# Order of the latent-attention score matmuls on TensorE, and the split of the final layer norm's output rows between two engines

A Trainium2 kernel in raw Bass, reviewed for correctness before it was run.

## The reference

~~~python
import jax, jax.numpy as jnp
from jax import lax
import numpy as np
D_MODEL = 1024
BATCH = 1
SEQ = 256
DEPTH = 2
DEC_BATCH = 1
DEC_SEQ = 32
PAST_LEN = 128
CHUNK = 64
Q_BLOCK = 128
HEAD_DIM = 64
ROPE_THETA = 10000.0
N_HEADS_A = 4
N_KV_A = 2
WINDOW_A = 128
N_HEADS_B = 4
N_IDX_HEADS = 4
IDX_DIM = 64
TOPK_MAX = 256
N_HEADS_C = 4
N_HEADS_D = 4
Q_LORA = 256
KV_LORA = 128
NOPE_DIM = 64
ROPE_DIM = 32
V_DIM_D = 64
D_MIX = (N_HEADS_A + N_HEADS_B + N_HEADS_C) * HEAD_DIM + N_HEADS_D * V_DIM_D
D_FF = 2816
DN_ALPHA = (2 * DEPTH) ** 0.25
DN_BETA = (8 * DEPTH) ** -0.25
LN_EPS = 1e-5
RMS_EPS = 1e-6
IN_SPLITS = (
    N_HEADS_A * HEAD_DIM, N_KV_A * HEAD_DIM, N_KV_A * HEAD_DIM,
    N_HEADS_B * HEAD_DIM, HEAD_DIM, HEAD_DIM,
    N_IDX_HEADS * IDX_DIM, IDX_DIM, N_IDX_HEADS,
    N_HEADS_C * HEAD_DIM, N_HEADS_C * HEAD_DIM, N_HEADS_C * HEAD_DIM,
    Q_LORA, KV_LORA, ROPE_DIM,
)
D_IN = sum(IN_SPLITS)
kernel_name = 'hybrid_streaming_encoder_step'
def layer_norm(x, g, b):
    xf = x.astype(jnp.float32)
    mu = jnp.mean(xf, -1, keepdims=True)
    var = jnp.mean(jnp.square(xf - mu), -1, keepdims=True)
    return ((xf - mu) * lax.rsqrt(var + LN_EPS) * g + b).astype(x.dtype)
def rms_norm(x, g):
    xf = x.astype(jnp.float32)
    return (xf * lax.rsqrt(jnp.mean(xf * xf, -1, keepdims=True) + RMS_EPS) * g).astype(x.dtype)
def rope(x, pos):
    half = x.shape[-1] // 2
    inv = jnp.power(ROPE_THETA, -jnp.arange(half, dtype=jnp.float32) / half)
    ang = pos.astype(jnp.float32)[:, None] * inv[None, :]
    cos = jnp.cos(ang)[:, None, :]
    sin = jnp.sin(ang)[:, None, :]
    x1 = x[..., :half].astype(jnp.float32)
    x2 = x[..., half:].astype(jnp.float32)
    return jnp.concatenate([x1 * cos - x2 * sin, x2 * cos + x1 * sin], -1).astype(x.dtype)
def swiglu(x, w_gate, w_up, w_down):
    return (jax.nn.silu(x @ w_gate) * (x @ w_up)) @ w_down
def chunk_visible(q_pos, k_pos):
    return (k_pos // CHUNK)[None, :] <= (q_pos // CHUNK)[:, None]
def sweep_query_blocks(fn, q_args, q_pos):
    S = q_pos.shape[0]
    if S <= Q_BLOCK:
        return fn(*q_args, q_pos)
    nb = S // Q_BLOCK
    def blocks(a):
        return jnp.swapaxes(a.reshape((a.shape[0], nb, Q_BLOCK) + a.shape[2:]), 0, 1)
    xs = (tuple(blocks(a) for a in q_args), q_pos.reshape(nb, Q_BLOCK))
    out = lax.map(lambda z: fn(*z[0], z[1]), xs)
    out = jnp.swapaxes(out, 0, 1)
    return out.reshape((out.shape[0], S) + out.shape[3:])
def project(h, pos, w_in, g_cq, g_ckv, w_uq):
    B, S, _ = h.shape
    offs = np.cumsum(IN_SPLITS)[:-1].tolist()
    (qa, ka, va, qb, kb, vb, qi, ki, wi, qc, kc, vc, cq, ckv, kr) = jnp.split(h @ w_in, offs, axis=-1)
    qd = (rms_norm(cq, g_cq) @ w_uq).reshape(B, S, N_HEADS_D, NOPE_DIM + ROPE_DIM)
    qd = jnp.concatenate([qd[..., :NOPE_DIM], rope(qd[..., NOPE_DIM:], pos)], -1)
    return dict(
        qa=rope(qa.reshape(B, S, N_HEADS_A, HEAD_DIM), pos),
        ka=rope(ka.reshape(B, S, N_KV_A, HEAD_DIM), pos),
        va=va.reshape(B, S, N_KV_A, HEAD_DIM),
        qb=rope(qb.reshape(B, S, N_HEADS_B, HEAD_DIM), pos),
        kb=rope(kb.reshape(B, S, 1, HEAD_DIM), pos).reshape(B, S, HEAD_DIM),
        vb=vb,
        qi=rope(qi.reshape(B, S, N_IDX_HEADS, IDX_DIM), pos),
        ki=rope(ki.reshape(B, S, 1, IDX_DIM), pos).reshape(B, S, IDX_DIM),
        wi=wi * (N_IDX_HEADS * IDX_DIM) ** -0.5,
        qc=qc.reshape(B, S, N_HEADS_C, HEAD_DIM),
        kc=kc.reshape(B, S, N_HEADS_C, HEAD_DIM),
        vc=vc.reshape(B, S, N_HEADS_C, HEAD_DIM),
        qd=qd,
        ckv=rms_norm(ckv, g_ckv),
        kr=rope(kr.reshape(B, S, 1, ROPE_DIM), pos).reshape(B, S, ROPE_DIM),
    )
def sink_attend(q, k, v, sinks, mask):
    kv, g = q.shape[-3], q.shape[-2]
    s = jnp.einsum('...tkgd,...skd->...kgts', q, k).astype(jnp.float32) * HEAD_DIM ** -0.5
    if mask is not None:
        s = jnp.where(mask, s, -jnp.inf)
    sink = sinks.astype(jnp.float32).reshape(kv, g, 1, 1)
    m = jnp.maximum(jnp.max(s, -1, keepdims=True), sink)
    p = jnp.exp(s - m)
    p = p / (jnp.sum(p, -1, keepdims=True) + jnp.exp(sink - m))
    return jnp.einsum('...kgts,...skd->...tkgd', p.astype(v.dtype), v)
def swa_banded(q, k, v, sinks):
    B, S, H, D = q.shape
    nb, W, G = S // CHUNK, WINDOW_A // CHUNK, N_HEADS_A // N_KV_A
    qb = q.reshape(B, nb, CHUNK, N_KV_A, G, D)
    def band(x):
        xb = x.reshape(B, nb, CHUNK, N_KV_A, D)
        xp = jnp.pad(xb, ((0, 0), (W, 0), (0, 0), (0, 0), (0, 0)))
        return jnp.concatenate([xp[:, j:j + nb] for j in range(W + 1)], axis=2)
    src = jnp.arange(nb)[:, None] - W + jnp.arange(W + 1)[None, :]
    valid = jnp.repeat(src >= 0, CHUNK, axis=1)
    o = sink_attend(qb, band(k), band(v), sinks, valid[:, None, None, None, :])
    return o.reshape(B, S, H * D)
def dsa_block(q, qi, w, q_pos, k, v, ki, k_pos, topk):
    logits = jnp.einsum('bthd,bsd->bths', qi, ki)
    score = jnp.einsum('bths,bth->bts', jax.nn.relu(logits), w).astype(jnp.float32)
    score = jnp.where(chunk_visible(q_pos, k_pos), score, -jnp.inf)
    top_val, sel = lax.top_k(score, topk)
    valid = jnp.isfinite(top_val)
    gather = jax.vmap(lambda a, i: a[i])
    kg = gather(k, sel)
    vg = gather(v, sel)
    s = jnp.einsum('bthd,btkd->bhtk', q, kg).astype(jnp.float32) * HEAD_DIM ** -0.5
    s = jnp.where(valid[:, None], s, -jnp.inf)
    p = jax.nn.softmax(s, axis=-1)
    return jnp.einsum('bhtk,btkd->bthd', p.astype(vg.dtype), vg)
def sb_block(q, q_pos, k, v, k_pos):
    z = jnp.einsum('bthd,bshd->bhts', q, k).astype(jnp.float32) * HEAD_DIM ** -0.5
    causal = k_pos[None, :] < q_pos[:, None]
    log_beta = jax.nn.log_sigmoid(z)
    log_keep = jnp.where(causal, jax.nn.log_sigmoid(-z), 0.0)
    between = lax.cumsum(log_keep, axis=3, reverse=True) - log_keep
    a = jnp.where(causal, jnp.exp(log_beta + between), 0.0)
    return jnp.einsum('bhts,bshd->bthd', a.astype(v.dtype), v)
def mla_keys(ckv, kr, w_ukv):
    B, L, _ = ckv.shape
    kv = (ckv @ w_ukv).reshape(B, L, N_HEADS_D, NOPE_DIM + V_DIM_D)
    k = jnp.concatenate([kv[..., :NOPE_DIM],
                         jnp.broadcast_to(kr[:, :, None, :], (B, L, N_HEADS_D, ROPE_DIM))], -1)
    return k, kv[..., NOPE_DIM:]
def chunk_causal_attend(q, q_pos, k, v, k_pos):
    s = jnp.einsum('bthd,bshd->bhts', q, k).astype(jnp.float32) * (NOPE_DIM + ROPE_DIM) ** -0.5
    s = jnp.where(chunk_visible(q_pos, k_pos), s, -jnp.inf)
    p = jax.nn.softmax(s, axis=-1)
    return jnp.einsum('bhts,bshd->bthd', p.astype(v.dtype), v)
def mix_prompt(h, w_in, sinks, g_cq, g_ckv, w_uq, w_ukv, w_o):
    B, S, _ = h.shape
    pos = jnp.arange(S, dtype=jnp.int32)
    p = project(h, pos, w_in, g_cq, g_ckv, w_uq)
    o_a = swa_banded(p['qa'], p['ka'], p['va'], sinks)
    topk = min(TOPK_MAX, S // 4)
    o_b = sweep_query_blocks(
        lambda q, qi, w, qp: dsa_block(q, qi, w, qp, p['kb'], p['vb'], p['ki'], pos, topk),
        (p['qb'], p['qi'], p['wi']), pos)
    o_c = sweep_query_blocks(lambda q, qp: sb_block(q, qp, p['kc'], p['vc'], pos), (p['qc'],), pos)
    k_d, v_d = mla_keys(p['ckv'], p['kr'], w_ukv)
    o_d = sweep_query_blocks(lambda q, qp: chunk_causal_attend(q, qp, k_d, v_d, pos), (p['qd'],), pos)
    o = jnp.concatenate([o_a, o_b.reshape(B, S, -1), o_c.reshape(B, S, -1), o_d.reshape(B, S, -1)], -1) @ w_o
    state = (p['ka'][:, -WINDOW_A:], p['va'][:, -WINDOW_A:], p['kb'], p['vb'], p['ki'],
             p['kc'], p['vc'], p['ckv'], p['kr'])
    return o, state
def mix_step(h, caches, w_in, sinks, g_cq, g_ckv, w_uq, w_ukv, w_o):
    (c_ak, c_av, c_bk, c_bv, c_bi, c_ck, c_cv, c_dl, c_dr) = caches
    B, T, _ = h.shape
    P = c_bk.shape[1]
    pos = P + jnp.arange(T, dtype=jnp.int32)
    k_pos = jnp.arange(P + T, dtype=jnp.int32)
    p = project(h, pos, w_in, g_cq, g_ckv, w_uq)
    ka = jnp.concatenate([c_ak, p['ka']], 1)
    va = jnp.concatenate([c_av, p['va']], 1)
    qa = p['qa'].reshape(B, T, N_KV_A, N_HEADS_A // N_KV_A, HEAD_DIM)
    o_a = sink_attend(qa, ka, va, sinks, None).reshape(B, T, -1)
    kb = jnp.concatenate([c_bk, p['kb']], 1)
    vb = jnp.concatenate([c_bv, p['vb']], 1)
    ki = jnp.concatenate([c_bi, p['ki']], 1)
    topk = min(TOPK_MAX, (P + T) // 4)
    o_b = dsa_block(p['qb'], p['qi'], p['wi'], pos, kb, vb, ki, k_pos, topk)
    kc = jnp.concatenate([c_ck, p['kc']], 1)
    vc = jnp.concatenate([c_cv, p['vc']], 1)
    o_c = sb_block(p['qc'], pos, kc, vc, k_pos)
    k_d, v_d = mla_keys(jnp.concatenate([c_dl, p['ckv']], 1), jnp.concatenate([c_dr, p['kr']], 1), w_ukv)
    o_d = chunk_causal_attend(p['qd'], pos, k_d, v_d, k_pos)
    o = jnp.concatenate([o_a, o_b.reshape(B, T, -1), o_c.reshape(B, T, -1), o_d.reshape(B, T, -1)], -1) @ w_o
    state = (ka[:, -WINDOW_A:], va[:, -WINDOW_A:], p['kb'], p['vb'], p['ki'],
             p['kc'], p['vc'], p['ckv'], p['kr'])
    return o, state
def encoder_layer(h, mixer, ln_g, ln_b, f_gate, f_up, f_down):
    h = layer_norm(DN_ALPHA * h + 0.5 * swiglu(h, f_gate[0], f_up[0], f_down[0]), ln_g[0], ln_b[0])
    o, state = mixer(h)
    h = layer_norm(DN_ALPHA * h + o, ln_g[1], ln_b[1])
    h = layer_norm(DN_ALPHA * h + 0.5 * swiglu(h, f_gate[1], f_up[1], f_down[1]), ln_g[2], ln_b[2])
    return h, state
def setup_inputs(seed: int = 0) -> dict:
    key = jax.random.key(seed)
    ks = jax.random.split(key, 24)
    def nrm(k, shape, scale):
        return jax.random.normal(k, shape, jnp.float32) * scale
    win = min(WINDOW_A, PAST_LEN)
    return {
        'x_prompt': nrm(ks[0], (BATCH, SEQ, D_MODEL), 1.0),
        'x_sample': nrm(ks[1], (DEC_BATCH, DEC_SEQ, D_MODEL), 1.0),
        'cache_a_k': nrm(ks[2], (DEPTH, DEC_BATCH, win, N_KV_A, HEAD_DIM), 1.0),
        'cache_a_v': nrm(ks[3], (DEPTH, DEC_BATCH, win, N_KV_A, HEAD_DIM), 1.0),
        'cache_b_k': nrm(ks[4], (DEPTH, DEC_BATCH, PAST_LEN, HEAD_DIM), 1.0),
        'cache_b_v': nrm(ks[5], (DEPTH, DEC_BATCH, PAST_LEN, HEAD_DIM), 1.0),
        'cache_b_kidx': nrm(ks[6], (DEPTH, DEC_BATCH, PAST_LEN, IDX_DIM), 1.0),
        'cache_c_k': nrm(ks[7], (DEPTH, DEC_BATCH, PAST_LEN, N_HEADS_C, HEAD_DIM), 1.0),
        'cache_c_v': nrm(ks[8], (DEPTH, DEC_BATCH, PAST_LEN, N_HEADS_C, HEAD_DIM), 1.0),
        'cache_d_ckv': nrm(ks[9], (DEPTH, DEC_BATCH, PAST_LEN, KV_LORA), 1.0),
        'cache_d_krope': nrm(ks[10], (DEPTH, DEC_BATCH, PAST_LEN, ROPE_DIM), 1.0),
        'ln_g': 1.0 + nrm(ks[11], (DEPTH, 3, D_MODEL), 0.02),
        'ln_b': nrm(ks[12], (DEPTH, 3, D_MODEL), 0.02),
        'ffn_gate': nrm(ks[13], (DEPTH, 2, D_MODEL, D_FF), D_MODEL ** -0.5),
        'ffn_up': nrm(ks[14], (DEPTH, 2, D_MODEL, D_FF), D_MODEL ** -0.5),
        'ffn_down': nrm(ks[15], (DEPTH, 2, D_FF, D_MODEL), DN_BETA * D_FF ** -0.5),
        'w_in': nrm(ks[16], (DEPTH, D_MODEL, D_IN), D_MODEL ** -0.5),
        'attn_sinks': nrm(ks[17], (DEPTH, N_HEADS_A), 0.5),
        'g_cq': 1.0 + nrm(ks[18], (DEPTH, Q_LORA), 0.02),
        'g_ckv': 1.0 + nrm(ks[19], (DEPTH, KV_LORA), 0.02),
        'w_uq': nrm(ks[20], (DEPTH, Q_LORA, N_HEADS_D * (NOPE_DIM + ROPE_DIM)), Q_LORA ** -0.5),
        'w_ukv': nrm(ks[21], (DEPTH, KV_LORA, N_HEADS_D * (NOPE_DIM + V_DIM_D)), KV_LORA ** -0.5),
        'w_o': nrm(ks[22], (DEPTH, D_MIX, D_MODEL), DN_BETA * D_MIX ** -0.5),
    }
def reference(x_prompt, x_sample, cache_a_k, cache_a_v, cache_b_k, cache_b_v, cache_b_kidx,
              cache_c_k, cache_c_v, cache_d_ckv, cache_d_krope,
              ln_g, ln_b, ffn_gate, ffn_up, ffn_down, w_in, attn_sinks, g_cq, g_ckv, w_uq, w_ukv, w_o):
    hp, hs = x_prompt, x_sample
    states_p, states_s = [], []
    for l in range(DEPTH):
        mix_w = (w_in[l], attn_sinks[l], g_cq[l], g_ckv[l], w_uq[l], w_ukv[l], w_o[l])
        caches = (cache_a_k[l], cache_a_v[l], cache_b_k[l], cache_b_v[l], cache_b_kidx[l],
                  cache_c_k[l], cache_c_v[l], cache_d_ckv[l], cache_d_krope[l])
        norm_ffn = (ln_g[l], ln_b[l], ffn_gate[l], ffn_up[l], ffn_down[l])
        hp, st_p = encoder_layer(hp, lambda h: mix_prompt(h, *mix_w), *norm_ffn)
        hs, st_s = encoder_layer(hs, lambda h: mix_step(h, caches, *mix_w), *norm_ffn)
        states_p.append(st_p)
        states_s.append(st_s)
    (a_k_p, a_v_p, b_k_p, b_v_p, b_i_p, c_k_p, c_v_p, d_l_p, d_r_p) = [jnp.stack(z) for z in zip(*states_p)]
    (a_k_s, a_v_s, b_k_s, b_v_s, b_i_s, c_k_s, c_v_s, d_l_s, d_r_s) = [jnp.stack(z) for z in zip(*states_s)]
    return (hp, hs,
            a_k_p, a_v_p, b_k_p, b_v_p, b_i_p, c_k_p, c_v_p, d_l_p, d_r_p,
            a_k_s, a_v_s, b_k_s, b_v_s, b_i_s, c_k_s, c_v_s, d_l_s, d_r_s)
_drawn_inputs = setup_inputs
def setup_inputs(seed=0):
    import zlib
    import numpy as np
    out = dict(_drawn_inputs(seed))
    spreads = {}
    factors = {'cache_c_k': 4.801,
     'cache_d_krope': 3.36,
     'attn_sinks': 54.134,
     'g_cq': 8.0,
     'g_ckv': 2.867}
    for name, (base, spread) in spreads.items():
        noise = np.random.default_rng([zlib.crc32(name.encode()), seed]).standard_normal(out[name].shape)
        drawn = base * np.exp(spread * noise) if base else spread * noise
        out[name] = __import__('jax').numpy.asarray(drawn.astype(out[name].dtype))
    for name, factor in factors.items():
        out[name] = (out[name] * factor).astype(out[name].dtype)
    return out
~~~

## The kernel before

This version passed the check below.

Parts that the change does not touch are left out, as marked.

~~~python
from contextlib import ExitStack
import concourse.bass as bass
from concourse import mybir
ALU = mybir.AluOpType
ACT = mybir.ActivationFunctionType
F32 = mybir.dt.float32
F32R = mybir.dt.float32r
BF16 = mybir.dt.bfloat16
AX_X = mybir.AxisListType.X
P = 128
DEPTH = 2
D_MODEL, D_FF = 1024, 2816
SEQ, DEC, PAST = 256, 32, 128
TOK = SEQ + DEC
KEYS = TOK + PAST
SKEYS = PAST + DEC
KD = D_MODEL // P
KF = D_FF // P
HD = 64
Q_LORA, KV_LORA, ROPE_D = 256, 128, 32
V_A, V_B, V_C, W_I, V_R = 0, 128, 192, 448, 452
V_TOK = 484
STRIP = V_TOK // 4
TOPK_PROMPT, TOPK_SAMPLE = min(256, SEQ // 4), min(256, SKEYS // 4)
DN_ALPHA = (2 * DEPTH) ** 0.25
LN_EPS, RMS_EPS = 1e-5, 1e-6
HIDE = -1e30
TAKEN = -3e38
CH = 2048
GU_CHUNKS = KF
DOWN_SPLIT = (8, 8, 6)
DOWN_CHUNKS = 4 * len(DOWN_SPLIT)
FFN_CHUNKS = GU_CHUNKS + DOWN_CHUNKS
TM_CHUNKS, FM_CHUNKS = 2, 9
MIX_CHUNKS = TM_CHUNKS + FM_CHUNKS + 1
WO_CHUNKS = 4
FFN0_AT, MIX_AT = 0, FFN_CHUNKS
WO_AT = MIX_AT + MIX_CHUNKS
FFN1_AT = WO_AT + WO_CHUNKS
LAYER_CHUNKS = FFN1_AT + FFN_CHUNKS
TM_AT = MIX_AT + 2
POOL_LOW = tuple(range(WO_AT, FFN1_AT))
NRAW, NSPLIT = 3, 3
TURN, ALONE = 6, 4
TURNS = (GU_CHUNKS - ALONE) // TURN
assert TURNS * TURN + ALONE == GU_CHUNKS and TURN % NRAW == 0 and TURN % NSPLIT == 0
EARLY = (0, 1, 2, 3, 4)
EARLY_FFN, EARLY_MIX = 2, 2
BY_DVE = 3
ZW = SEQ + DEC + 2
# ... lines 51 to 66 left out
QI, QB, QA, QC = 0, 2, 4, 6
KI, KB, KA, CKV, KC, KR = 0, 1, 2, 3, 4, 6
FM_TILES = ((0, 1), (2, 3), (4, 5), (6, 7), (8, 9), (10, 11), (12,), (13,), (14,))
TILES, PAIRS = 15, 6
T_QI, T_KK, T_KA, T_KC, T_QC, T_QA, T_CQ, T_CKV, T_QB = 0, 2, 3, 4, 6, 8, 10, 12, 13
ROPES = ((T_QI, QI), (T_KK, None), (T_QA, QA), (T_QB, QB))
ROPED = 5
RUN = ("C", "A", "B", "D")
SOFT = ("A", "B", "D")
SCORES_AT = (2, 0, 4)
T_BANK = ((4, 5, 2, 3), (0, 1, 4, 5), (0, 1, 4, 5))
WO_ROW = {"A": 0, "B": 1, "C": 2, "D": 3}
D_SWAP = 3
TM_BANK = (2, 3, 6)
PV_BANK = (0, 4, 2, 0)
WO_PARTS = (("C", "A"), ("B", "D"))
SLOT = {"A": lambda h: h, "C": lambda h: h, "B": lambda h: 2 * (h % 2) + h // 2, "D": lambda h: 2 * (h % 2) + h // 2}
def tile_bank(t):
    return (0, 1, 4, 5, 7, 2)[t] if t < 6 else 7 - t % 2
def encoder_program(nc, weights, x_in, ln_gb, rms_g, sinks, k_cache, v_cache, tables, mats, masks, kr_tables,
                    out_y, out_k, out_ka, out_v, out_vs, out_va):
    ctx = ExitStack()
    with ctx:
# ... lines 90 to 167 left out
        ps = ctx.enter_context(nc.psum_tensor("ps", [P, 8, 512], F32))
# ... lines 169 to 174 left out
        m_blk0, m_a1, m_c1 = msk[:, 0:128], msk[:, 128:384], msk[:, 384:640]
        m_strict, id_bf = msk[:, 640:896], msk[:, 896:1024]
        rep_bf, _ = sb("rep_bf", [32, P], BF16, offset=max(ends))
        later_r, _ = sb("later_r", [P, P], F32R, offset=max(ends) + 256)
        def sem(name):
            return ctx.enter_context(nc.semaphore(name))
# ... lines 181 to 189 left out
        second_high, second_low = sem("second_high"), sem("second_low")
        high_ready = sem("high_ready")
        low_ready = sem("low_ready")
        chunk_used = sem("chunk_used")
        x_high_ready, x_low_ready = sem("x_high_ready"), sem("x_low_ready")
        h_ready = sem("h_ready")
        silu_ready, gated_ready = sem("silu_ready"), sem("gated_ready")
        hid_high_ready, hid_low_ready = sem("hid_high_ready"), sem("hid_low_ready")
        tile6_ready = sem("tile6_ready")
        z_ready = sem("z_ready")
        zsq_ready = sem("zsq_ready")
        zsq_added = sem("zsq_added")
        zsum_ready, zsqsum_ready = sem("zsum_ready"), sem("zsqsum_ready")
        all_squares_ready = sem("all_squares_ready")
        mean_ready, stat_ready = sem("mean_ready"), sem("stat_ready")
        zx_high_ready, zx_low_ready = sem("zx_high_ready"), sem("zx_low_ready")
        mean_copied = sem("mean_copied")
        columns_ready, half_low_ready = sem("columns_ready"), sem("half_low_ready")
        tokens_low_ready = sem("tokens_low_ready")
        tile_high_ready, tile_low_ready = sem("tile_high_ready"), sem("tile_low_ready")
        early_read, early_scaled = sem("early_read"), sem("early_scaled")
        msq_ready, var_ready = sem("msq_ready"), sem("var_ready")
        rstd_ready = sem("rstd_ready")
        centered, norm_ready = sem("centered"), sem("norm_ready")
        last_centered = sem("last_centered")
        values_copied = sem("values_copied")
        samples_read, rotary_copied = sem("samples_read"), sem("rotary_copied")
        half_ready, proj_copied = sem("half_ready"), sem("proj_copied")
        swapped, swap_read = sem("swapped"), sem("swap_read")
        rows_turned = [sem(f"rows_turned{r}") for r in range(4)]
        roped = sem("roped")
        squares_merged = sem("squares_merged")
        latent_squared, latent_summed = sem("latent_squared"), sem("latent_summed")
        latent_rstd_ready, latent_ready = sem("latent_rstd_ready"), sem("latent_ready")
        latent_high_ready, latent_low_ready = sem("latent_high_ready"), sem("latent_low_ready")
        d_projected = sem("d_projected")
        d_copied = sem("d_copied")
        logits_ready, relu_ready, scored = sem("logits_ready"), sem("relu_ready"), sem("scored")
        topk_done = sem("topk_done")
        scores_ready, max_ready, sink_ready = sem("scores_ready"), sem("max_ready"), sem("sink_ready")
        exp1_ready, exp_ready, probs_ready = sem("exp1_ready"), sem("exp_ready"), sem("probs_ready")
        transposed = sem("transposed")
        t_copied_act, t_copied_dve = sem("t_copied_act"), sem("t_copied_dve")
        c_scores_ready, c_log_ready = sem("c_scores_ready"), sem("c_log_ready")
        softplus_ready = sem("softplus_ready")
        c_high_ready, c_low_ready = sem("c_high_ready"), sem("c_low_ready")
        kr_roped, kr_projected, kr_copied, k_shared = sem("kr_roped"), sem("kr_projected"), sem("kr_copied"), sem("k_shared")
        c_sum_ready, c_weights_ready = sem("c_sum_ready"), sem("c_weights_ready")
        weighted_ready = sem("weighted_ready")
# ... lines 239 to 249 left out
        def down_bank(q):
            return (6, 4)[q % 2]
        def turned(r):
            return cq_x[:, :, :] if r == 1 else relu_l[:, 0:2 * TOK].rearrange("p (j t) -> p j t", j=2)
        def rotated_at(r):
# ... lines 255 to 287 left out
        def turn_blocks(eng, r):
            for b in range(4):
                other = b + 1 - 2 * (b % 2)
                eng.dma_start(turned(r)[32 * b:32 * b + 32], rope_x[32 * other:32 * other + 32, r % 2, :, :])\
                    .then_inc(rows_turned[r], 16)
        block = ctx.enter_context(nc.Block())
        @block.sync
        def _(sp):
            def load(l, local, m):
# ... lines 297 to 300 left out
                if c >= NRAW:
                    sp.wait_ge(low_ready, TURN * m + (c - NRAW + 1))
                if local in (TM_AT + NRAW, TM_AT + NRAW + 1):
                    sp.wait_ge(samples_read, 2 * l + local - TM_AT - NRAW + 1)
                sp.dma_start(raw[:, local % NRAW, 0:n], src).then_inc(raw_landed[c % NRAW], 16)
            def turn_rows(l, r):
                sp.wait_ge(proj_copied, TILES * l + rotated_at(r))
                if r == 2:
                    sp.wait_ge(scored, 3 * l + 1)
                if r == 3:
                    sp.wait_ge(roped, ROPED * l + 3)
                turn_blocks(sp, r)
            for pair in range(4):
                sp.dma_start(first_part(raw[:, 0, :], pair), first_part(weights[0, 0], pair)).then_inc(first_landed[pair], 16)
                sp.dma_start(hT[:, 2 * pair:2 * pair + 2, :], x_in[:, 2 * pair:2 * pair + 2, :]).then_inc(x_landed[pair], 16)
            for pair in range(4):
                sp.dma_start(first_part(raw[:, 1, :], pair), first_part(weights[0, 1], pair))\
                    .then_inc(second_landed[pair] if pair < 3 else raw_landed[1], 16)
            for l in range(DEPTH):
                local = 2 * int(l == 0)
                while local < LAYER_CHUNKS:
                    if local in (FFN0_AT + ALONE, FFN1_AT + ALONE):
                        with sp.Fori(0, TURNS) as m:
                            for u in range(TURN):
                                load(l, local + u, m)
                        local += TURNS * TURN
                    else:
                        if local == TM_AT + NRAW:
                            turn_rows(l, 1)
                        if local == WO_AT:
                            turn_rows(l, 2)
                        if local == WO_AT + 3:
                            turn_rows(l, 3)
                        load(l, local, 0)
                        local += 1
            for pair in range(4):
                sp.wait_ge(h_ready, KD * (3 * DEPTH - 1) + 2 * pair + 2)
                sp.dma_start(out_y[:, 2 * pair:2 * pair + 2, :], hT[:, 2 * pair:2 * pair + 2, :]).then_inc(y_stored, 16)
            sp.wait_ge(y_stored, 4 * 16)
        @block.gpsimd
        def _(pool):
            pool.wait_ge(raw_landed[1], 16)
            for dst, src in ((tab, tables), (mat, mats), (gb, ln_gb), (rg, rms_g), (snk, sinks), (kr_tab, kr_tables)):
                pool.dma_start(dst[:], src).then_inc(const_landed, 16)
            pool.dma_start(msk[:, 0:1024], masks[:, 0:1024]).then_inc(const_landed, 16)
            pool.dma_start(rep_bf[:, :], masks[0:32, 1024:1152]).then_inc(const_landed, 16)
            links = [0]
            def link(ins):
                links[0] += 1
                ins.then_inc(pool_link, 1)
                pool.wait_ge(pool_link, links[0])
            def square_sums(n):
                for q in (1, 2):
                    pool.wait_ge(zsq_ready, 5 * n + q + 1)
                    pool.tensor_tensor(zsqsum[:, :, :], zsqsum[:, :, :], zsq[:, :, :], ALU.add).then_inc(zsq_added, 1)
                    pool.wait_ge(zsq_added, squares_added(n, q))
                ins = pool.tensor_tensor(zsqsum[:, 0, :], zsqsum[:, 0, :], zsqsum[:, 1, :], ALU.add)
                if n % 3 == 1:
                    ins.then_inc(zsqsum_ready, 1)
                    return
                link(ins)
                pool.wait_ge(zsq_ready, 5 * n + 4)
                pool.tensor_tensor(zsqsum[:, 0, :], zsqsum[:, 0, :], zsq[:, 0, :], ALU.add).then_inc(zsqsum_ready, 1)
            def low(l, local):
                c = l * LAYER_CHUNKS + local
# ... lines 366 to 402 left out
        def _(pe):
# ... lines 404 to 519 left out
            def center_last():
                for j in range(BY_DVE, KD):
# ... lines 522 to 525 left out
                    pe.matmul(out, ident, minus_mean[:, :], start=False, stop=True, skip_group_check=True)\
                        .then_inc(last_centered, 1)
            def early_tile(n, k):
                c = next_chunks(n)
# ... lines 530 to 583 left out
            def scores(l, s, slots, hidden1, hidden0, samples):
# ... lines 585 to 597 left out
                for out, m in masked([(hidden1[0](b1 + g), hidden1[1]) for g in range(2)]):
                    mm = pe.matmul(out, id_bf, m, start=False, stop=True, skip_group_check=True)
                mm.then_inc(scores_ready, 1)
                for out, m in masked([(hidden0[0](b0 + g), hidden0[1]) for g in range(2)]):
                    mm = pe.matmul(out, id_bf, m, start=False, stop=True, skip_group_check=True)
                if SOFT[s] == "B":
                    pe.matmul(ps[:, b0, 256:416], rep_bf[:, :], hide_b[0:32, 384:544], start=False, stop=False,
                              skip_group_check=True)
                q, k = samples
                pe.matmul(ps[:, b0, 256:384], q, k[:, TOK:KEYS], start=False, stop=True, skip_group_check=True)
                mm = pe.matmul(ps[:, b0, 384:416], q, k[:, SEQ:TOK], start=False, stop=True, skip_group_check=True)
                mm.then_inc(scores_ready, 1)
            def scores_d():
                b1, b0 = SCORES_AT[2], SCORES_AT[2] + 2
                slots = [(i, g) for i in range(2) for g in range(2)]
                nope = [(qn[head(g), i, :], kn[head(g), i, :]) for i, g in slots]
                turned = [(qd_rot[32 * h:32 * h + 32, :], kT[32 * h:32 * h + 32, KR, :]) for h in (2 * i + g for i, g in slots)]
                def window_d(pairs, of):
                    for (i, g), (q, k) in zip(slots, pairs):
                        if i in of:
                            mm = pe.matmul(ps[:, b1 + g, 256 * i:256 * i + 256], q[:, 128:256], k[:, 0:256],
                                           start=(pairs is nope and i == 0), stop=(pairs is turned), skip_group_check=True)
                    return mm
                def first_d(pairs, of):
                    for (i, g), (q, k) in zip(slots, pairs):
                        if i in of:
                            mm = pe.matmul(ps[:, b0 + g, 128 * i:128 * i + 128], q[:, 0:128], k[:, 0:128],
                                           start=(pairs is nope and i == 0), stop=(pairs is turned), skip_group_check=True)
                    return mm
                window_d(nope, (0, 1))
                first_d(nope, (0, 1))
                window_d(turned, (0,))
                first_d(turned, (0,))
                for out, m in masked([(last_chunk(b1 + g), m_c1[:, 192:256]) for g in range(2)] +
                                     [(second_chunk(b0 + g), m_blk0[:, 64:128]) for g in range(2)]):
                    mm = pe.matmul(out, id_bf, m, start=False, stop=True, skip_group_check=True)
                link(mm)
                window_d(turned, (1,)).then_inc(scores_ready, 1)
                first_d(turned, (1,))
                for pairs, last in ((nope, False), (turned, True)):
                    for lo, hi, keys in ((256, 384, slice(TOK, KEYS)), (384, 416, slice(SEQ, TOK))):
                        for (i, g), (q, k) in zip(slots, pairs):
                            rows = 32 * (2 * g + i)
                            mm = pe.matmul(ps[rows:rows + 32, b0, lo:hi], q[:, SEQ:TOK], k[:, keys],
                                           start=False, stop=last, skip_group_check=True)
                mm.then_inc(scores_ready, 1)
            def bcast(m, n):
                return m.rearrange("p (o k) -> p o k", o=1).to_broadcast([P, n, m.shape[-1]])
            def transposes(l, s):
                pe.wait_ge(probs_ready, 3 * l + s + 1)
                pr = prob[:, s % 2, :]
                for g in range(4):
                    bank = T_BANK[s][g]
                    if SOFT[s] == "B" and g == 0:
                        pe.wait_ge(part_added, 4 * l + 1)
                    if SOFT[s] == "B" and g == 2:
                        pe.wait_ge(exp1_ready, 3 * l + 3)
                    if g < 3:
                        for h in range(4):
                            src = pr[:, 128 * h:128 * h + 128] if g == 0 else \
                                pr[:, 512 + 256 * h + 128 * (g - 1):512 + 256 * h + 128 * g]
# ... lines 659 to 721 left out
            ONE, OTHER, BOTH = range(0, 2), range(2, 4), range(0, 4)
# ... lines 723 to 765 left out
            def mixer(l):
# ... lines 767 to 800 left out
                def sample_tokens():
                    pe.wait_ge(h_ready, KD * event)
                    for k in range(KD):
                        w = chunk(TM_AT + k // 4)[0].rearrange("p (k n) -> p k n", k=4)[:, k % 4, :]
# ... lines 805 to 942 left out
        def _(act):
# ... lines 944 to 1002 left out
            def early_high(n, j):
                if n in EARLY:
                    act.activation(zx_high[:, j, 0:TOK], z[:, j, :], ACT.Copy,
                                   scale=gb[:, n // 3, n % 3, 0, j:j + 1]).then_inc(zx_high_ready, 1)
            def early_columns(n):
                return act.activation(zx_high[:, :, TOK:ZW].rearrange("p k c -> p c k"), gb[:, n // 3, n % 3, :, :], ACT.Copy)
            def square(n, q):
                act.wait_ge(z_ready, 5 * n + q + 1)
# ... lines 1011 to 1022 left out
                else:
# ... lines 1024 to 1040 left out
                    early_high(n, 2 * q + 1)
            def normed(n, first, end):
                for j in range(first, end):
                    act.wait_ge(norm_ready, KD * n + j + 1)
                    act.activation(hT[:, j, :], z[:, j, :], ACT.Identity,
                                   bias=gb[:, n // 3, n % 3, 1, j:j + 1]).then_inc(h_ready, 1)
            def norm(n):
                l, which = n // 3, n % 3
                act.wait_ge(mean_ready, n + 1)
                act.activation(msq[:, :], stat_banks(n)[0], ACT.Square, scale=1.0 / D_MODEL).then_inc(msq_ready, 1)
                act.activation(minus_mean[:, :], stat_banks(n)[0], ACT.Copy, scale=-1.0 / D_MODEL).then_inc(mean_copied, 1)
                if n in EARLY:
                    high_until(next_chunks(n) + NSPLIT)
                act.wait_ge(var_ready, n + 1)
                link(act.activation(rstd[:, :], var[:, :], ACT.Ln))
                act.activation(rstd[:, :], rstd[:, :], ACT.Exp, scale=-0.5).then_inc(rstd_ready, 1)
                if n < 3 * DEPTH - 1:
                    for j in range(1, KD):
                        act.wait_ge(norm_ready, KD * n + j + 1)
                        act.activation(x_high[:, j, :], z[:, j, :], ACT.Identity,
                                       bias=gb[:, l, which, 1, j:j + 1]).then_inc(x_high_ready, 1)
                        if which > 0 and j == 4:
                            act.preload_act_table_set("silu_and_others")
                        if j == (3 if which == 0 else 6):
                            high_until(next_chunks(n) + NSPLIT + 1)
                    high_until(next_chunks(n) + NSPLIT + (n in EARLY))
                normed(n, 0, KD if which > 0 else 4)
                if n in EARLY and which > 0:
                    high_until(next_chunks(n) + NSPLIT + 2)
            def softmax(l, s, scale):
                b1, b0 = SCORES_AT[s], SCORES_AT[s] + 2
                pr, neg, total = prob[:, s % 2, :], neg_m[:, s % 2, :], sums[:, s % 2, :]
                act.wait_ge(max_ready, 2 * (3 * l + s) + 1)
                for h in range(4):
                    ins = act.activation(pr[:, 512 + 256 * h:768 + 256 * h], ps[:, b1 + h // 2, 256 * (h % 2):256 * (h % 2) + 256],
                                         ACT.Exp, bias=neg[:, h:h + 1], scale=scale, accum_out=total[:, h:h + 1])
                ins.then_inc(exp1_ready, 1)
                act.wait_ge(max_ready, 2 * (3 * l + s + 1))
                for h in range(4):
                    act.activation(pr[:, 128 * h:128 * h + 128], ps[:, b0 + h // 2, 128 * (h % 2):128 * (h % 2) + 128],
                                   ACT.Exp, bias=neg[:, 4 + h:5 + h], scale=scale, accum_out=total[:, 4 + h:5 + h])
                if s == 0:
                    act.wait_ge(sink_ready, l + 1)
                    act.activation(sink_e[:, :], top_s[:, :], ACT.Exp)
                act.activation(pr[:, 1536:1696], ps[:, b0, 256:416], ACT.Exp, bias=neg[:, 8:9], scale=scale,
                               accum_out=total[:, 8:9]).then_inc(exp_ready, 1)
            def copy_t(l, s):
                for g in ((0, 1, 2) if s == 0 else (0, 2)):
                    act.wait_ge(transposed, 4 * (3 * l + s) + g + 1)
                    if g == 0 and s > 0:
                        act.wait_ge(weighted_ready, 4 * l + s + 1)
# ... lines 1092 to 1100 left out
            def mixer(l):
# ... lines 1102 to 1128 left out
                high_until(base + 5)
                act.wait_ge(h_ready, KD * 3 * l + 4)
                act.wait_ge(x_low_ready, KD * (3 * l + 2))
                to_rope(1, 0)
                to_rope(1, 1)
                act.wait_ge(early_scaled, early_before(3 * l) + 1)
                for j in range(2):
                    act.activation(rope_x[:, 0, j, :], silu_g[:, j, :], ACT.Identity,
                                   bias=shift[:, j, 1:2]).then_inc(proj_copied, 1)
                normed(3 * l, 4, KD)
                act.wait_ge(chunk_used, base + 4)
                for b in (1, 0):
# ... lines 1141 to 1228 left out
            for pair in range(4):
# ... lines 1230 to 1233 left out
                for j in (2 * pair, 2 * pair + 1):
                    act.activation(x_high[:, j, :], hT[:, j, :], ACT.Copy).then_inc(x_high_ready, 1)
            for pair in range(4):
                act.wait_ge(second_landed[pair] if pair < 3 else raw_landed[1], 16)
# ... lines 1238 to 1247 left out
        def _(dve):
# ... lines 1249 to 1285 left out
            def ffn(l, i):
# ... lines 1287 to 1304 left out
                def early_gate():
# ... lines 1306 to 1320 left out
                    dve.scalar_tensor_tensor(out=gated[:, 0, :], in0=gated[:, 0, :], scalar=shift[:, 1, 1:2],
                                             in1=silu_g[:, 0, :], op0=ALU.add, op1=ALU.mult).then_inc(gated_ready, 1)
                for t in range(ALONE):
                    if f > 0 and t == 0:
# ... lines 1325 to 1339 left out
            def residual(n, q, used, after):
# ... lines 1341 to 1347 left out
                for tiles in ((2 * q, 2),) if q < 3 else ((6, 1), (7, 1)):
# ... lines 1349 to 1354 left out
                    if n % 3 == 1:
                        dve.tensor_tensor(zt, zt, out, ALU.add).then_inc(z_ready, 1)
                    else:
                        dve.scalar_tensor_tensor(out=zt, in0=hT[:, at_:at_ + count, :], scalar=DN_ALPHA,
                                                 in1=out, op0=ALU.mult, op1=ALU.add).then_inc(z_ready, 1)
                    if at_ == 6:
                        dve.wait_ge(z_ready, 5 * n + 4)
# ... lines 1362 to 1366 left out
                    if at_ == 7 and sums_whole(n):
                        dve.wait_ge(z_ready, 5 * (n + 1))
                        dve.tensor_tensor(zsum[:, 0, :], zsum[:, 0, :], z[:, 7, :], ALU.add).then_inc(zsum_ready, 1)
                        dve.wait_ge(zsqsum_ready, n + 1)
                        dve.wait_ge(zsq_ready, 5 * (n + 1))
# ... lines 1372 to 1384 left out
                dve.wait_ge(z_ready, 5 * n + q + 1)
                link(dve.tensor_tensor(zsum[:, :, :], z[:, 0:2, :] if q == 1 else zsum[:, :, :], zq, ALU.add))
                if q == 2:
                    link(dve.tensor_tensor(zsum[:, 0, :], zsum[:, 0, :], zsum[:, 1, :], ALU.add))
                if n % 3 != 1:
                    early_low(n, q)
            def early_columns(n):
                dve.tensor_tensor(zx_low[:, :, TOK:ZW].rearrange("p k c -> p c k"), gb[:, n // 3, n % 3, :, :],
                                  zx_high[:, :, TOK:ZW].rearrange("p k c -> p c k").bitcast(F32), ALU.subtract)
            def early_low(n, q):
                if n not in EARLY:
                    return
                l, which = n // 3, n % 3
                if n == q == 0:
                    dve.wait_ge(const_landed, 8 * 16)
                if q == 0 and which != 1:
                    dve.wait_ge(zx_high_ready, KD * early_before(n) + 1)
                    early_columns(n)
                for j in (2 * q, 2 * q + 1):
                    dve.wait_ge(zx_high_ready, KD * early_before(n) + j + 1)
                    dve.scalar_tensor_tensor(out=zx_low[:, j, 0:TOK], in0=z[:, j, :], scalar=gb[:, l, which, 0, j:j + 1],
                                             in1=zx_high[:, j, 0:TOK].bitcast(F32), op0=ALU.mult,
                                             op1=ALU.subtract).then_inc(zx_low_ready, 1)
            def norm(n):
                l, which = n // 3, n % 3
                def center(j):
                    dve.tensor_tensor(z[:, j, :], minus_mean[:, :], z[:, j, :], ALU.add).then_inc(centered, 1)
                def scale(j):
                    if n in EARLY or j < BY_DVE:
                        dve.wait_ge(centered, KD * n + j + 1)
                        x = z[:, j, :]
                    else:
                        dve.wait_ge(last_centered, j - BY_DVE + 1)
                        x = ps[:, last_bank(j), 0:TOK]
                    dve.scalar_tensor_tensor(out=z[:, j, :], in0=x, scalar=gb[:, l, which, 0, j:j + 1],
                                             in1=rstd[:, :], op0=ALU.mult, op1=ALU.mult).then_inc(norm_ready, 1)
                def high_first():
                    if n == 3 * DEPTH - 1:
                        return
                    dve.wait_ge(norm_ready, KD * n + 1)
                    dve.tensor_scalar(x_high[:, 0, :], z[:, 0, :], gb[:, l, which, 1, 0:1], None, ALU.add)                       .then_inc(x_high_ready, 1)
                def low(j):
                    if n == 3 * DEPTH - 1:
                        return
                    dve.wait_ge(x_high_ready, KD * (n + 1) + j + 1)
                    dve.scalar_tensor_tensor(out=x_low[:, j, :], in0=z[:, j, :], scalar=gb[:, l, which, 1, j:j + 1],
                                             in1=x_high[:, j, :].bitcast(F32), op0=ALU.add,
                                             op1=ALU.subtract).then_inc(x_low_ready, 1)
                dve.wait_ge(msq_ready, n + 1)
                dve.wait_ge(stat_ready, n + 1)
                link(dve.scalar_tensor_tensor(out=var[:, :], in0=stat_banks(n)[1], scalar=1.0 / D_MODEL, in1=msq[:, :],
                                              op0=ALU.mult, op1=ALU.subtract))
                dve.tensor_scalar(var[:, :], var[:, :], 0.0, LN_EPS, ALU.max, ALU.add).then_inc(var_ready, 1)
                dve.wait_ge(mean_copied, n + 1)
                center(0)
                center(1)
                if n in EARLY:
                    low_half(next_chunks(n) + 2, 0, half_low_ready)
                dve.wait_ge(rstd_ready, n + 1)
                scale(0)
                high_first()
                if n not in EARLY:
                    for j in range(2, BY_DVE):
                        center(j)
                    for j in range(1, KD):
                        scale(j)
                    return
                low(0)
                scale(1)
                for j in range(2, KD):
                    center(j)
                    if j > 2:
                        low(j - 2)
                    scale(j)
                    if n in EARLY and j == (3 if which == 0 else 4):
                        low_half(next_chunks(n) + 2, 1)
                low(KD - 2)
                low(KD - 1)
            def key_rotation(l):
                for rows in (slice(32, 64), slice(64, 128)):
                    ins = dve.memset(v_tok[rows, 2, V_R:V_TOK], 0.0)
                link(ins)
                dve.wait_ge(values_copied, 3 * l + 2)
                dve.wait_ge(rotary_copied, l + 1)
                x = v_tok[:, :, V_R:V_TOK].rearrange("p b (h n) -> p b h n", h=2)
                cos, sin = kr_tab[:, 0, :, :], kr_tab[:, 1, :, :]
                for h in range(2):
                    dve.tensor_tensor(kr_a[:, :, h, :], x[:, :, h, :], cos, ALU.mult)
                for h in range(2):
                    ins = dve.tensor_tensor(kr_b[:, :, h, :], x[:, :, 1 - h, :], sin, ALU.mult)
                link(ins)
                dve.tensor_tensor(kr_t[:, :, 0, :], kr_a[:, :, 0, :], kr_b[:, :, 0, :], ALU.subtract)
                dve.tensor_tensor(kr_t[:, :, 1, :], kr_a[:, :, 1, :], kr_b[:, :, 1, :], ALU.add).then_inc(kr_roped, 1)
            def rope_cos(r):
                return qn[:, :, :] if r == 1 else rope_a[:, :, :]
            def rope_first(l, r):
                dve.wait_ge(proj_copied, TILES * l + rotated_at(r))
                if r == 0:
                    dve.wait_ge(h_ready, KD * (3 * l + 1))
                link(dve.tensor_tensor(rope_cos(r), rope_x[:, r % 2, :, :],
                                       tab[:, 0, 1:2, :].to_broadcast([P, 2, TOK]), ALU.mult))
            def rope_rest(l, r):
                dve.wait_ge(rows_turned[r], turned_count(l))
                link(dve.tensor_tensor(rope_b[:, :, :], turned(r),
                                       tab[:, 1, 1:2, :].to_broadcast([P, 2, TOK]), ALU.mult))
                if r == 3:
                    out_low(l, 1)
                tile = ROPES[r][1]
                if tile is None:
                    cos = rope_cos(r)
                    dve.tensor_tensor(kT[0:64, KI, 0:TOK], cos[0:64, 0, :], rope_b[0:64, 0, :], ALU.add)
                    dve.tensor_tensor(kT[64:128, KB, 0:TOK], cos[64:128, 0, :], rope_b[64:128, 0, :], ALU.add)
                    ins = dve.tensor_tensor(kT[:, KA, 0:TOK], cos[:, 1, :], rope_b[:, 1, :], ALU.add)
                else:
                    if r >= 2:
                        for g in range(2):
                            rows = slice(64 * g, 64 * g + 64)
                            dve.tensor_tensor(qs[rows, r - 2, 64 * g:64 * g + 64].rearrange("p (i t) -> p i t", i=2),
                                              rope_a[rows, :, SEQ:TOK], rope_b[rows, :, SEQ:TOK], ALU.add)
                    ins = dve.tensor_tensor(qT[:, tile:tile + 2, :], rope_a[:, :, :], rope_b[:, :, :], ALU.add)
                ins.then_inc(roped, 1)
                dve.wait_ge(roped, ROPED * l + (2, 1, 3, 4)[r])
            def rope_d(l):
# ... lines 1508 to 1511 left out
                dve.wait_ge(swap_read, l + 1)
                dve.tensor_tensor(qd_rot[:, :], rope_a[:, 0, :], rope_b[:, 0, :], ALU.add).then_inc(roped, 1)
            s_blk1, s_rest = score[:, 0:256], score[:, 256:416]
            s_blk0, s_smp = s_rest[64:128, 0:128], s_rest[0:32, :]
            def weigh(l, out, mask, relu, h, b, rows):
# ... lines 1517 to 1519 left out
                else:
                    link(dve.scalar_tensor_tensor(out=out, in0=relu, scalar=w, in1=mask if h == 0 else out,
                                                  op0=ALU.mult, op1=ALU.add))
            def fixed_choice():
                dve.tensor_copy(later_r[:, :], minus_later)
# ... lines 1525 to 1552 left out
            def largest(l, s, scale):
# ... lines 1554 to 1570 left out
                if s == 0:
                    dve.wait_ge(max_ready, 2 * (3 * l + s + 1))
                    dve.tensor_tensor(top_s[:, :], sk, neg, ALU.add).then_inc(sink_ready, 1)
            def divide(l, s):
                dve.wait_ge(exp_ready, 3 * l + s + 1)
# ... lines 1576 to 1612 left out
            def mixer(l):
# ... lines 1614 to 1643 left out
                for half in range(2):
                    heads = slice(2 * half, 2 * half + 2)
                    dve.scalar_tensor_tensor(out=c_z[:, heads, :], in0=ps[:, 2 + 2 * half:4 + 2 * half, 0:448], scalar=0.0,
                                             in1=c_z[:, heads, :], op0=ALU.max, op1=ALU.add).then_inc(softplus_ready, 1)
                choose(8, 9)
                for half in range(2):
# ... lines 1650 to 1653 left out
                dve.wait_ge(latent_squared, 2 * l + 1)
                dve.tensor_tensor(cq_sq[:, 0, :], cq_sq[:, 0, :], cq_sq[:, 1, :], ALU.add).then_inc(squares_merged, 1)
                choose(9, 10)
                choose(10, 11)
# ... lines 1658 to 1835 left out
def kernel(**inputs):
# ... lines 1837 to 1852 left out
    k_cache = np.stack([np.tile(bi, (1, 2, 1)), np.tile(bk, (1, 2, 1)), ka, ins["cache_d_ckv"][:, 0].transpose(0, 2, 1),
                        kc[:, 0:128], kc[:, 128:256], np.tile(kr, (1, 4, 1))], 2)
# ... lines 1855 to 1862 left out
    args = [nc.dram_tensor(k, v.shape, mybir.dt.from_np(v.dtype), kind="ExternalInput").ap() for k, v in arrays.items()]
    args += [nc.dram_tensor(k, s, F32, kind="ExternalOutput").ap() for k, s in outs.items()]
# ... lines 1865 to 1881 left out
~~~

## The change

In `scores_d` the two chunk masks move ahead of the 32-row rotary matmuls. They are added right after the no-position products, and the one `link` now stands between the two groups of rotary matmuls that share PSUM banks. In the last layer norm the final row of `hT` is produced on the Vector engine straight after its scaling, so the Scalar engine writes seven rows instead of eight. The store of the last row pair waits on a new semaphore, `last_row_ready`, as well as on `h_ready`, which should shorten the tail of the kernel.

~~~diff
--- before.py
+++ after.py
@@ -210,9 +210,9 @@
         early_read, early_scaled = sem("early_read"), sem("early_scaled")
         msq_ready, var_ready = sem("msq_ready"), sem("var_ready")
         rstd_ready = sem("rstd_ready")
         centered, norm_ready = sem("centered"), sem("norm_ready")
-        last_centered = sem("last_centered")
+        last_centered, last_row_ready = sem("last_centered"), sem("last_row_ready")
         values_copied = sem("values_copied")
         samples_read, rotary_copied = sem("samples_read"), sem("rotary_copied")
         half_ready, proj_copied = sem("half_ready"), sem("proj_copied")
         swapped, swap_read = sem("swapped"), sem("swap_read")
@@ -333,9 +333,11 @@
                             turn_rows(l, 3)
                         load(l, local, 0)
                         local += 1
             for pair in range(4):
-                sp.wait_ge(h_ready, KD * (3 * DEPTH - 1) + 2 * pair + 2)
+                sp.wait_ge(h_ready, KD * (3 * DEPTH - 1) + min(2 * pair + 2, KD - 1))
+                if pair == 3:
+                    sp.wait_ge(last_row_ready, 1)
                 sp.dma_start(out_y[:, 2 * pair:2 * pair + 2, :], hT[:, 2 * pair:2 * pair + 2, :]).then_inc(y_stored, 16)
             sp.wait_ge(y_stored, 4 * 16)
         @block.gpsimd
         def _(pool):
@@ -625,14 +627,13 @@
                                            start=(pairs is nope and i == 0), stop=(pairs is turned), skip_group_check=True)
                     return mm
                 window_d(nope, (0, 1))
                 first_d(nope, (0, 1))
-                window_d(turned, (0,))
-                first_d(turned, (0,))
                 for out, m in masked([(last_chunk(b1 + g), m_c1[:, 192:256]) for g in range(2)] +
                                      [(second_chunk(b0 + g), m_blk0[:, 64:128]) for g in range(2)]):
-                    mm = pe.matmul(out, id_bf, m, start=False, stop=True, skip_group_check=True)
-                link(mm)
+                    pe.matmul(out, id_bf, m, start=False, stop=False, skip_group_check=True)
+                window_d(turned, (0,))
+                link(first_d(turned, (0,)))
                 window_d(turned, (1,)).then_inc(scores_ready, 1)
                 first_d(turned, (1,))
                 for pairs, last in ((nope, False), (turned, True)):
                     for lo, hi, keys in ((256, 384, slice(TOK, KEYS)), (384, 416, slice(SEQ, TOK))):
@@ -1063,9 +1064,9 @@
                             act.preload_act_table_set("silu_and_others")
                         if j == (3 if which == 0 else 6):
                             high_until(next_chunks(n) + NSPLIT + 1)
                     high_until(next_chunks(n) + NSPLIT + (n in EARLY))
-                normed(n, 0, KD if which > 0 else 4)
+                normed(n, 0, 4 if which == 0 else KD - (n == 3 * DEPTH - 1))
                 if n in EARLY and which > 0:
                     high_until(next_chunks(n) + NSPLIT + 2)
             def softmax(l, s, scale):
                 b1, b0 = SCORES_AT[s], SCORES_AT[s] + 2
@@ -1447,8 +1448,11 @@
                     for j in range(2, BY_DVE):
                         center(j)
                     for j in range(1, KD):
                         scale(j)
+                    dve.wait_ge(norm_ready, KD * (n + 1))
+                    dve.tensor_scalar(hT[:, KD - 1, :], z[:, KD - 1, :], gb[:, l, which, 1, KD - 1:KD], None,
+                                      ALU.add).then_inc(last_row_ready, 1)
                     return
                 low(0)
                 scale(1)
                 for j in range(2, KD):
~~~

## The check

The check is the build for the chip, then a run in the instruction-level simulator with its race detector on. The run must end, and the outputs must be finite and agree with the reference within bounds. The ways it can end:

A. it passes
B. a data race: two accesses to the same memory (SBUF, PSUM or DRAM) that nothing orders, a PSUM bank conflict among them
C. a semaphore race: a wait that different increments can meet, or an increment or clear that is not ordered with a wait and can change what the wait sees
D. deadlock or hang: instructions wait on each other for ever, whether the build finds the cycle, the simulator stops, or the run times out
E. NaN or inf turns up in an output or on the way
F. wrong values: finite, but they differ from the reference by more than the check allows
G. a read of memory that was never written or still holds another tile's data, or an access out of bounds
H. the build refuses the kernel: no space, an operand or instruction that the hardware rules do not allow, or a check of the builder such as low-precision accumulation
I. the chip stops the program with an error

## The review, before the run

**PSUM in `scores_d` (banks 4 to 7, least trusted).** `SCORES_AT[2]` is 4, so the window banks are 4 and 5 and the first-block banks are 6 and 7.

- Written-bits: the nope matmuls set `start` only at i == 0. The i == 1 half of each bank is then overwritten on clear bits. After `window_d(nope, (0, 1))` and `first_d(nope, (0, 1))`, every score column that the masks and rotary terms touch has been written, so the earlier masks accumulate.
- The sample columns 256:416 of bank 6 are still clear, and the first sample matmul overwrites them, as before.
- Stop flags: the masks now carry `stop=False`. The turned matmuls for i = 0 and i = 1 carry `stop=True` and cover both column halves.
- Values: -1e30 added before a finite rotary term stays about -1e30, and unmasked entries receive zero. The result does not change materially.

**Row tiles sharing a bank.**
- Turned h = 0 and h = 2 both write banks 4 and 6, from rows 0–31 and 64–95. h = 1 and h = 3 share banks 5 and 7.
- The Trainium skill's PSUM page says that writes from different row tiles of one mode into one bank and quadrant collide, so an ordering point is needed between i = 0 and i = 1.
- That point is now `link(first_d(turned, (0,)))`. Every turned i = 0 matmul of `window_d` and `first_d` is issued before it and every turned i = 1 matmul after it.

**Is a link on one 32-row matmul enough?**
- It is attached to h = 1, while h = 0 sits in another row tile. The old link was on a 128-row mask.
- The Trainium skill's TensorE page says matmuls complete in program order, so the last one covers the earlier ones.
- The passing code already leans on this. `window_d(turned, (1,)).then_inc(scores_ready, 1)` signals on h = 3 alone, yet it publishes bank 4, which h = 2 wrote.

**Mask (128 rows) followed by 32-row tiles without a wait.**
- `scores` already runs such a sequence: masks into `b0`, then the 32-row `rep_bf` matmul into `b0`.
- The old code ran turned i = 0 straight into the masks, and nope g = 1 (rows 64–127) into turned h = 1 (rows 32–63) of bank 5.
- The new mask uses all rows between those last two groups, so the order is no looser.

**Link and signal counts.** There is still one `link` per call and two `scores_ready` increments. `mm` is reassigned in the sample loop before its `then_inc`.

**`h_ready` counts.**
- For n = 5, `KD - (n == 3 * DEPTH - 1)` is 7, so the total is 40 + 7 = 47.
- The SP waits are 42, 44, 46 and `min(8, 7)`, giving 47. All are reachable.
- For n = 0 and 3 the end is 4, with the rest in `mixer`. For n = 1, 2 and 4 it is 8.
- The other visible `h_ready` waits refer to earlier norms. No visible one needs 48.

**`last_row_ready`.** Only n = 5 is outside `EARLY`, so the new block runs once and gives one increment for one wait. Pair 3 waits for row 6 through 47 and for row 7 through this semaphore before its DMA.

**`z[:, 7, :]` read after write on the Vector engine.** `dve.wait_ge(norm_ready, KD * (n + 1))` waits for 48. Eight `scale` calls in each of six norms reach exactly that.

**`hT[:, 7, :]` reuse.**
- Its last reader is the Vector engine's own residual for n = 5.
- That read precedes `z_ready`, the PE centring, `last_centered` = 5 and `scale(7)`.
- The Scalar engine's n = 4 write had to be finished before that residual read.
- The Scalar engine no longer touches row 7 at n = 5, so there is no write-write conflict.

**Operands.** The `tensor_scalar` has the same form as the one in `high_first`, with a [P, 1] slice of `gb`. One more semaphore on top of roughly a hundred stays below the 256 on the core, of which some are reserved.

The place that deserves least trust is the relocated link, which now rests on a partial-row matmul.

A 91, B 4, C 1, D 1, E 0.5, F 1.5, G 0.5, H 0.5, I 0.

Forecast: A.

## The result

The version passed the check. It also gave the right result on a Trainium2 chip.

## An earlier try

An earlier version of this change failed with a data race:

~~~text
PsumBankConflict: PSUM bank conflict (core 0): PE WRITE(ps) and the earlier PE WRITE(ps) both use PSUM bank 4, partitions 0-31, and nothing orders them: the earlier instruction is PE instruction #2230 and engine PE is only synchronized with PE instructions through #2202. PSUM collision: two Tensor Engine matmuls from different row tiles (stationary operands at SBUF partitions 0 and 64, tiling mode 32x128) write the same PSUM bank quadrant (partitions 0-127 and 0-127) without ordering. The PE array runs different row tiles of one tiling mode concurrently; on trn2 this is NRT error 1004 (PSUM_COLLISION) at 4 or more fp32 columns per matmul and silently wrong sums at 1-2 columns. Order the two with a semaphore wait, or put them on different banks. (neuron-cc's scheduler fences such pairs, in a pass concourse does not run; Tile serializes the accesses to each PSUM bank.)
Prior Instruction I-2659 :  PE Matmult out=[dt.float32@ps_set+2048:[[4096, 128], [1, 256]]] in=[dt.float32@kT_86_set+2496:[[2912, 32], [1, 256]], dt.float32@qd_rot_89_set+128:[[288, 32], [1, 128]]] start_tensor_calc=False stop_tensor_calc=True tile_size=(32, 128) tile_position=(0, 0) 
[cut]
~~~

From that version to this one:

~~~diff
--- before.py
+++ after.py
@@ -625,20 +625,22 @@
                         if i in of:
                             mm = pe.matmul(ps[:, b0 + g, 128 * i:128 * i + 128], q[:, 0:128], k[:, 0:128],
                                            start=(pairs is nope and i == 0), stop=(pairs is turned), skip_group_check=True)
                     return mm
                 window_d(nope, (0, 1))
                 first_d(nope, (0, 1))
                 for out, m in masked([(last_chunk(b1 + g), m_c1[:, 192:256]) for g in range(2)] +
                                      [(second_chunk(b0 + g), m_blk0[:, 64:128]) for g in range(2)]):
                     pe.matmul(out, id_bf, m, start=False, stop=False, skip_group_check=True)
-                window_d(turned, (0, 1)).then_inc(scores_ready, 1)
-                first_d(turned, (0, 1))
+                window_d(turned, (0,))
+                link(first_d(turned, (0,)))
+                window_d(turned, (1,)).then_inc(scores_ready, 1)
+                first_d(turned, (1,))
                 for pairs, last in ((nope, False), (turned, True)):
                     for lo, hi, keys in ((256, 384, slice(TOK, KEYS)), (384, 416, slice(SEQ, TOK))):
                         for (i, g), (q, k) in zip(slots, pairs):
                             rows = 32 * (2 * g + i)
                             mm = pe.matmul(ps[rows:rows + 32, b0, lo:hi], q[:, SEQ:TOK], k[:, keys],
                                            start=False, stop=last, skip_group_check=True)
                 mm.then_inc(scores_ready, 1)
             def bcast(m, n):
                 return m.rearrange("p (o k) -> p o k", o=1).to_broadcast([P, n, m.shape[-1]])
~~~

## Which parts matter

Each of these was run through the same check:

- the change without its part at lines 337 to 337 (from `sp.wait_ge(h_ready, KD * (3 * DEPTH - 1) + 2 * pair + 2)`) of the kernel before: deadlocked ("DeadlockException: Deadlock detected! / simulate(): machine quiescent with 5 timeline(s) still parked — deadlock: /   core 0 I-10999: parked on SemWait { wait: SyncWait { sync_type: semaphore, id: 97, ant_name: Some("barrier_Pool_Activation_PE_DVE_SP_release"), wait_mode: sem_ge_imm, wait_value: Some(1), wait_reg: None }, receive_overhead_ns: 4 }")
- the change without its part at lines 629 to 634 (from `window_d(turned, (0,))`) of the kernel before: passed the check

## Why

**The fence between rotary row tiles in `scores_d`.** This is the riskiest place, and the earlier try decides it. Rotary head h = 2i + g reads rows from 32·h and writes window bank b1 + g, with b1 = 4. Heads 0 and 2 therefore both write bank 4, from row tiles 0 and 64.

The earlier try ran `window_d(turned, (0, 1))` with no wait inside. The detector reported "stationary operands at SBUF partitions 0 and 64, tiling mode 32x128" on "PSUM bank 4". The reported earlier write starts at element 2048 of `ps`, which is 4 × 512, so bank 4. Its tile position is (0, 0), so it is the head 0 window product.

This version puts `link(first_d(turned, (0,)))` between the two groups. Both i = 0 groups are issued before it and both i = 1 groups after it. The diff from the earlier try to this version is only that split and the link, and the conflict is gone.

The link sits on head 1, the last i = 0 matmul, in bank 7. It must also cover head 0, which is in another row tile. The Trainium skill's TensorE page says that matmuls end in program order, and the detector accepted the wait.

**The order of masks and rotary products.** With the old order restored (`window_d(turned, (0,))`, `first_d(turned, (0,))`, masks, `link(mm)`) the check also passes. Moving the masks is thus not needed for correctness; a fence between i = 0 and i = 1 is.

The sums stay right because both nope calls come first, so every masked column has already been written when the `start=False` masks arrive. A mask of zero changes nothing, and a hidden column stays near -1e30 after a finite rotary term. Putting the masks before the nope products, whose `start` clears the bank's written-bits, would let a later product overwrite a mask (not run).

**The last `h_ready` count.** The Scalar engine now ends with `normed(5, 0, 7)`, so `h_ready` reaches 40 + 7 = 47. The SP waits become 42, 44, 46 and `min(8, 7)` + 40 = 47.

The run with the old wait kept deadlocked. In code order, SP stores pairs 0 to 2, then waits for 40 + 8 = 48 ahead of its last store. The Scalar engine's last visible increment, the 47th, belongs to row 6, and no visible code adds another. SP waits on the Scalar engine for an increment that never comes.

The one parked instruction printed waits on `barrier_Pool_Activation_PE_DVE_SP_release`. That fits an engine that has finished and waits for SP. The other parked timelines are not printed, so the SP line comes from the count and from which part was left out.

**Row 7 of `hT`.** The Vector engine waits for `norm_ready` at `KD * (n + 1)` = 48, which eight `scale` calls in each of six norms reach, before it reads `z[:, 7, :]`. The store of pair 3 waits for 47, which covers row 6, and for `last_row_ready`, which covers row 7. Only n = 5 is outside `EARLY`, so that semaphore gets one increment for its one wait.

Three slips are each not run. Dropping the `last_row_ready` wait would leave the store unordered with the Vector write. Dropping the `norm_ready` wait would leave a same-engine read after write without a semaphore. Keeping eight rows on the Scalar engine would give row 7 two writers.

**What the evidence does not settle.** No run removes any of those guards alone. No run shows which rule lets the 128-row masks be followed by 32-row tiles without a wait; the detector's message speaks only of row tiles of one tiling mode.

## On a chip

The code writes one PSUM bank from full-row masks and then from 32-row tiles with no wait between them; the collision text printed above covers only row tiles of one tiling mode, so a simulator pass alone leaves that pair to the chip. Here the chip run gave the right result, so that pair did no visible harm in that run. This rests on the code, the tool message and the reported chip result.

## The review in hindsight

The forecast was right, and the deciding step was the row-tile count: "Turned h = 0 and h = 2 both write banks 4 and 6, from rows 0–31 and 64–95." The earlier try failed on exactly that pair in bank 4. The review then found the ordering point, `link(first_d(turned, (0,)))`, and asked whether a wait on one 32-row matmul covers the other row tile. It answered from in-order completion and from a signal that the passing version already used.

The `h_ready` count was also exact: 47 increments against waits of 42, 44, 46 and 47. The run with the old wait kept shows what one count too many costs.

The review called the relocated link the least trusted place, and that is where the earlier try failed. It did not separate the two parts of that edit: moving the masks is harmless either way, while the fence is what counts.

One small gap remains. "The Scalar engine's n = 4 write had to be finished before that residual read" is stated without a line; the wait would lie in lines left out, so it could not be quoted.

## What to carry to other kernels

When matmuls on different row tiles of one tiling mode write the same PSUM bank and quadrant, list the bank and the start row of each, and find the semaphore wait or explicit drain between every colliding pair. When such a group is reordered, check that the wait still has all of the first group before it and all of the second after it. When one engine's share of a counted loop moves to another engine, recount the old semaphore's final value against every wait, and give the moved part its own signal where its increment would not be ordered with the others.
